# A change to a kernel

A Trainium2 kernel in Tile. Each change is traced through the code before it is run; then its result is given, and at the end why.

## The inputs

From the reference program:

~~~python
D_MODEL = 1024
BATCH = 1
SEQ = 1024
DEPTH = 2
N_MIXERS = 2
N_A_LAYERS = (DEPTH + 1) // 2
N_B_LAYERS = DEPTH // 2
RMS_EPS = 1e-6
LRU_WIDTH = D_MODEL
LRU_HEADS = 4
LRU_BLOCK = LRU_WIDTH // LRU_HEADS
CONV_WIDTH = 4
LRU_C = 8.0
RWKV_HEAD = 64
RWKV_HEADS = D_MODEL // RWKV_HEAD
DECAY_LORA = 64
AAA_LORA = 64
GATE_LORA = 128
RWKV_GN_EPS = 64e-5
MEM_LEN = 256
MEM_HEADS = 4
MEM_HEAD_DIM = D_MODEL // MEM_HEADS
D_FF = 4 * D_MODEL
kernel_name = "hybrid_rglru_rwkv7_memxattn"
~~~

The reference program's inputs, by name, type and shape:

~~~text
x: float32 [1, 1024, 1024]
mem: float32 [1, 256, 1024]
ln_gains: float32 [2, 6, 1024]
mem_norm: float32 [1024]
a_conv_w: float32 [1, 4, 1024]
a_conv_b: float32 [1, 1024]
a_w_in: float32 [1, 1024, 2048]
a_b_in: float32 [1, 2048]
a_gate_w: float32 [1, 2, 4, 256, 256]
a_gate_b: float32 [1, 2, 4, 256]
a_lambda: float32 [1, 1024]
a_w_out: float32 [1, 1024, 1024]
a_b_out: float32 [1, 1024]
b_mu: float32 [1, 6, 1024]
b_w_rkv: float32 [1, 3, 1024, 1024]
b_w0: float32 [1, 1024]
b_w1: float32 [1, 1024, 64]
b_w2: float32 [1, 64, 1024]
b_a0: float32 [1, 1024]
b_a1: float32 [1, 1024, 64]
b_a2: float32 [1, 64, 1024]
b_g1: float32 [1, 1024, 128]
b_g2: float32 [1, 128, 1024]
b_k_k: float32 [1, 1024]
b_k_a: float32 [1, 1024]
b_r_k: float32 [1, 16, 64]
b_gn_g: float32 [1, 1024]
b_gn_b: float32 [1, 1024]
b_w_o: float32 [1, 1024, 1024]
c_w_q: float32 [2, 1024, 1024]
c_w_kv: float32 [2, 1024, 2048]
c_w_o: float32 [2, 1024, 1024]
m_w_up: float32 [2, 1024, 4096]
m_w_down: float32 [2, 4096, 1024]
~~~

## The kernel

This version passes the check below. Parts that the changes do not touch are left out, as marked.

~~~python
from contextlib import ExitStack
import concourse.bass as bass
import concourse.tile as tile
from concourse import mybir
from concourse.masks import make_identity
F32 = mybir.dt.float32
F32R = mybir.dt.float32r
AF = mybir.ActivationFunctionType
ALU = mybir.AluOpType
AX = mybir.AxisListType
PSUM = bass.MemoryType.PSUM
DRAM = bass.MemoryType.DRAM
BUFS = {"u": 38, "wr": 4}
D = 1024
KT = 8
EPS = 1e-6
class Nothing:
    def __getattr__(self, name):
        return self
    def __getitem__(self, key):
        return self
    def __call__(self, *a, **k):
        return self
    def __iter__(self):
        return iter([self, self])
class Net:
    def __init__(self, ctx, tc, I, plan=None):
        self.rec = plan is None
        self.plan = [] if self.rec else plan
        self.taken = self.loaded = self.split_done = 0
        self.raws, self.parts = {}, {}
# ... lines 32 to 34 left out
        if self.rec:
            self.tc = self.nc = self.ctx = Nothing()
            ctx = tc = Nothing()
        else:
            self.tc, self.nc, self.ctx = tc, tc.nc, ctx
        self.cpool = ctx.enter_context(tc.tile_pool(name="cp", bufs=1))
        self.up = ctx.enter_context(tc.tile_pool(name="up", bufs=1))
        self.zp = ctx.enter_context(tc.tile_pool(name="zp", bufs=1))
        self.sp = ctx.enter_context(tc.tile_pool(name="sp", bufs=24))
        self.pstack = None
        self.psum_layout(4, 0)
        self.dp = ctx.enter_context(tc.tile_pool(name="dp", bufs=1, space=DRAM))
# ... lines 47 to 53 left out
    def nm(self, s):
        self.n += 1
        return f"{s}{self.n}"
    def const(self, shape, name):
        return self.cpool.tile(shape, F32, name=name, tag=name)
    def unit(self, dt=F32, tag="u"):
        return self.up.tile([128, 1024], dt, name=self.nm(tag), tag=tag, bufs=BUFS[tag])
    def big(self, dt=F32):
        return self.zp.tile([128, 8, 1024], dt, name=self.nm("z"), tag="z")
    def halves(self, t):
        return t.rearrange("p (h k) t -> p h (k t)", h=2).rearrange("p h (k t) -> p h k t", t=512)
    def small(self, n=4):
        return self.sp.tile([128, 4], F32, name=self.nm("s"), tag="s")[:, :n]
    def psum_layout(self, two, one):
        if self.rec:
            self.pp = self.pq = Nothing()
            return
        if self.pstack is not None:
            self.pstack.close()
        self.pstack = self.ctx.enter_context(ExitStack())
        pool = lambda n, b: self.pstack.enter_context(self.tc.tile_pool(name=self.nm(n), bufs=b, space=PSUM))
        self.pp = pool("pp", two)
        self.pq = pool("pq", one) if one else None
    def psum(self):
        return self.pp.tile([128, 1024], F32, name=self.nm("p"), tag="p")
    def bank(self):
        return self.pq.tile([128, 512], F32, name=self.nm("q"), tag="q")
    def dram(self, shape):
        n = self.nm("d")
        return self.dp.tile(shape, F32, name=n, tag=n)
# ... lines 84 to 86 left out
        def add(name, ap, n):
            rows.append((name, ap.rearrange("a (k p) -> (a k) p", p=128), n * 8))
# ... lines 89 to 109 left out
        def flush():
            nonlocal batch, start
            t = self.unit()
            o = 0
            for ap, n in batch:
                nc.sync.dma_start(t[o:o + n, 0:128], ap)
                o += n
            p = self.psum()
            nc.tensor.transpose(p[:, :o], t[:o, 0:128], self.ident[:o, :o])
            nc.vector.tensor_copy(self.colt[:, start:start + o], p[:, :o])
            start += o
            batch = []
# ... lines 122 to 128 left out
    def col(self, name, k):
        i = self.coli[name] + k
        return self.colt[:, i:i + 1]
    def colv(self, name, n=8):
        i = self.coli[name]
        return self.colt[:, i:i + n]
    def bcast(self, row):
        t = self.unit()
        self.nc.sync.dma_start(t, row.partition_broadcast(128))
        return t
    def split(self, src, h=None, l=None, view=None):
        h = self.unit(F32R) if h is None else h
        l = self.unit(F32R) if l is None else l
        hv, lv = (h, l) if view is None else (view(h), view(l))
        self.nc.scalar.copy(hv, src)
        self.nc.vector.tensor_sub(lv, src, hv)
        return h, l
# ... lines 146 to 162 left out
    def take(self, desc):
# ... lines 164 to 174 left out
        self.advance(i)
        return self.parts.pop(i)
    def advance(self, i):
        while self.split_done < min(self.loaded, i + 1 + self.depth):
            j = self.split_done
            self.parts[j] = self.split(self.raws.pop(j))
            self.split_done += 1
    def wf(self, w, f):
        return self.take(("f", w[:, f * 128:f * 128 + 128]))
    def wk(self, rows):
        return self.take(("k", rows if isinstance(rows, list) else [rows]))
    def mm3(self, o, a, b, first, last):
        ah, al = a
        bh, bl = b
        mm = self.nc.tensor.matmul
        mm(o, ah, bh, start=first, stop=False)
        mm(o, ah, bl, start=False, stop=False)
        mm(o, al, bh, start=False, stop=last)
    def rstd(self, src, junk, n=D, eps=EPS):
        nc = self.nc
        ss = self.small(1)
        nc.scalar.activation(junk, src, AF.Square, accum_out=ss)
        v = self.small(1)
        nc.gpsimd.tensor_scalar(v, ss, 1.0 / n, eps, ALU.mult, ALU.add)
        r = self.small(1)
        nc.gpsimd.tensor_tensor(r, v, self.nhalf[:, :1], ALU.pow)
        return r
    def prenorm_tile(self, x):
        o = self.unit()
        r = self.rstd(x, o)
        self.nc.vector.tensor_scalar(o, x, r, None, ALU.mult)
        return o
    def half(self, n=512):
        m = 1024 // n
        h = [self.unit(F32R) for _ in range(KT // m)]
        l = [self.unit(F32R) for _ in range(KT // m)]
        at = lambda t, k: t[k // m][:, (k % m) * n:(k % m) * n + n]
        return [(at(h, k), at(l, k)) for k in range(KT)]
    def transpose_in(self, xs, g, raw=None):
        nc = self.nc
        n = 128 * len(xs)
        dst = self.half(n)
        for k in range(KT):
# ... lines 218 to 223 left out
            h, l = dst[k]
            nc.scalar.activation(h, o, AF.Copy, scale=gc)
            nc.vector.scalar_tensor_tensor(l, o, gc, h, ALU.mult, ALU.subtract)
            if raw is not None:
                nc.scalar.activation(raw[:, k, :], o, AF.Copy, scale=gc)
        return dst
    def fphase(self, w, fs, x, evac):
        for i in range(0, len(fs), 2):
            pair = fs[i:i + 2]
            ws = [self.wf(w, f) for f in pair]
            ps = [self.psum() for _ in pair]
            for hf in range(2):
                for (wh, wl), p in zip(ws, ps):
                    for k in range(KT):
                        ks = slice(k * 128, k * 128 + 128)
                        s = slice(hf * 512, hf * 512 + 512)
                        self.mm3(p[:, s], (wh[:, ks], wl[:, ks]), x[hf][k],
                                 k == 0, k == KT - 1)
            for f, p in zip(pair, ps):
                evac(f, p)
    def tphase(self, rows, z, post):
        zs = {}
        def zsplit(tt):
            if tt < 8:
                zs[tt] = self.split(z[:, :, tt * 128:tt * 128 + 128], view=lambda t: t.rearrange("p (k t) -> p k t", t=128))
        zsplit(0)
        ws = [self.wk(r) for r in rows]
        zsplit(1)
        for tt in range(8):
            zsplit(tt + 2)
            zh, zl = zs.pop(tt)
            p = self.psum()
            for k in range(KT):
# ... lines 257 to 262 left out
    def tail(self, grow, xsrc, xdst, nextg, raw=None, last=False):
        nc = self.nc
        gb = self.bcast(grow)
        st = {"xs": []}
        xt = []
        rawt = None if raw is None else self.halves(raw)
        def post(tt, src):
            o = self.unit()
# ... lines 271 to 276 left out
            if last:
                return
            st["xs"].append(self.prenorm_tile(x))
            if tt % 4 == 3:
                xt.append(self.transpose_in(st["xs"], nextg, None if raw is None else rawt[:, tt // 4]))
                st["xs"] = []
        return post, xt if raw is None else (rawt, xt)
    def head(self, x, g, raw=None):
        xt = []
        rawt = None if raw is None else self.halves(raw)
        for hf in range(2):
            xs = []
            for i in range(4):
                t = self.unit()
                self.nc.sync.dma_start(t, x[(hf * 4 + i) * 128:(hf * 4 + i) * 128 + 128, :])
                xs.append(self.prenorm_tile(t))
            xt.append(self.transpose_in(xs, g, None if raw is None else rawt[:, hf]))
        return xt if raw is None else (rawt, xt)
    def lncol(self, layer, i):
        return self.coli["ln"] + (layer * 6 + i) * 8
    def rglru_cols(self):
# ... lines 298 to 301 left out
        nc.scalar.activation(a, lam, AF.Abs)
        nc.scalar.activation(a, a, AF.Exp, scale=-1.0)
        nc.scalar.activation(b, a, AF.Ln, bias=1.0)
        nc.vector.tensor_scalar(c, lam, -1.0, 0.0, ALU.mult, ALU.max)
# ... lines 306 to 309 left out
    def rglru(self, xt, post):
# ... lines 311 to 316 left out
        def u_head(hd):
            def evac(f, p):
                k = f - 8
                u = self.unit()
                nc.scalar.activation(u, p, AF.Identity, bias=self.col("b_in", f))
                c = self.unit()
                cw = lambda tap: self.col("conv_w", tap * 8 + k)
                nc.vector.tensor_scalar(c, u, cw(3), self.col("conv_b", k), ALU.mult, ALU.add)
                for s in (1, 2, 3):
                    nc.vector.scalar_tensor_tensor(c[:, s:], u[:, :1024 - s], cw(3 - s), c[:, s:], ALU.mult, ALU.add)
                conv[k] = (c, *self.split(c))
            self.fphase(w_in, [8 + 2 * hd, 9 + 2 * hd], xt, evac)
        def g_head(hd):
            wh, wl = self.take(("g", I["a_gate_w"][0, :, hd]))
            for j in range(2):
                k = 2 * hd + j
                t = []
                for g in range(2):
                    p = self.psum()
                    for hf in range(2):
                        s = slice(hf * 512, hf * 512 + 512)
                        for i in range(2):
                            o = (g * 2 + i) * 256 + j * 128
                            _, ch, cl = conv[2 * hd + i]
                            self.mm3(p[:, s], (wh[:, o:o + 128], wl[:, o:o + 128]), (ch[:, s], cl[:, s]), i == 0, i == 1)
                    y = self.unit()
                    nc.scalar.activation(y, p, AF.Tanh, bias=self.gbh[:, g * 8 + k:g * 8 + k + 1], scale=0.5)
                    t.append(y)
                t1, t2 = t
                sc = self.sp2[:, k:k + 1]
                nc.scalar.activation(t1, t1, AF.Tanh, bias=sc, scale=sc)
                q = self.unit()
                nc.vector.tensor_scalar(q, t1, 1.0, None, ALU.add)
# ... lines 350 to 359 left out
        def y_tiles(fs):
            def evac(f, p):
                y = self.unit()
                nc.scalar.activation(y, p, AF.Gelu_apprx_tanh, bias=self.col("b_in", f))
                ys[f] = y
            self.fphase(w_in, fs, xt, evac)
        def mix(f):
            nc.vector.tensor_mul(z[:, f, :], ys.pop(f), hs.pop(f))
        for hd in range(4):
            u_head(hd)
# ... lines 370 to 376 left out
        def post_b(tt, p):
            t = self.unit()
            nc.vector.tensor_add(t, p, bb)
            post(tt, t)
        w = I["a_w_out"][0]
        self.tphase([w[k * 128:k * 128 + 128, :] for k in range(KT)], z, post_b)
    def memkv(self, layer):
# ... lines 384 to 392 left out
        for q in range(2):
# ... lines 394 to 399 left out
            kt.append(self.split(p))
        ps = [self.psum() for _ in range(2)]
        for k in range(KT):
            wh, wl = self.wk(w[k * 128:k * 128 + 128, 1024:2048])
            for mt in range(2):
                ms = slice(mt * 128, mt * 128 + 128)
                for n in range(2):
                    s = slice(n * 512, n * 512 + 512)
                    self.mm3(ps[mt][:, s], (mt_[k][0][:, ms], mt_[k][1][:, ms]), (wh[:, s], wl[:, s]), k == 0, k == KT - 1)
        vt = [self.split(p) for p in ps]
        return kt, vt
    def xattn(self, layer, xt, post):
        nc, I = self.nc, self.I
        q = {}
        def evac(f, p):
            q[f] = self.split(p)
# ... lines 416 to 418 left out
        def scores(hd, hf):
# ... lines 420 to 434 left out
            for i in range(4):
                s = slice(i * 256, i * 256 + 256)
                nc.scalar.activation(e[:, s], p[:, s], AF.Exp, bias=mx[:, i:i + 1], scale=1.0 / 16.0, accum_out=sm[:, i:i + 1])
            nc.vector.reciprocal(sm, sm)
            for i in range(4):
# ... lines 440 to 442 left out
        def flip(e):
            p = self.psum()
            for mt in range(2):
                for i in range(4):
                    nc.tensor.transpose(p[:, mt * 512 + i * 128:mt * 512 + i * 128 + 128],
                                        e[:, i * 256 + mt * 128:i * 256 + mt * 128 + 128], self.ident)
            return self.split(p)
        def values(hd, hf, pt):
            ph, pl = pt
            p = self.psum()
            for j in range(2):
                c = slice(hd * 256 + j * 128, hd * 256 + j * 128 + 128)
                for mt in range(2):
                    s = slice(mt * 512, mt * 512 + 512)
                    vh, vl = vt[mt]
                    self.mm3(p[:, j * 512:j * 512 + 512], (vh[:, c], vl[:, c]), (ph[:, s], pl[:, s]), mt == 0, mt == 1)
            nc.scalar.copy(z[:, 2 * hd:2 * hd + 2, hf * 512:hf * 512 + 512], p.rearrange("p (j t) -> p j t", t=512))
        steps = [(hd, hf) for hd in range(4) for hf in range(2)]
        es, pts = {}, {}
        for i in range(len(steps) + 2):
            if i < len(steps):
                es[i] = scores(*steps[i])
            if 1 <= i <= len(steps):
                pts[i - 1] = flip(es.pop(i - 1))
            if i >= 2:
                values(*steps[i - 2], pts.pop(i - 2))
        w = I["c_w_o"][layer]
        self.tphase([w[k * 128:k * 128 + 128, :] for k in range(KT)], z, post)
    def mlp(self, layer, xt, acc, post, late=None):
        nc, I = self.nc, self.I
        up, down = I["m_w_up"][layer], I["m_w_down"][layer]
        NC = 16
        def do_up(c):
            out = []
            def evac(f, p):
                r = self.unit()
                nc.scalar.activation(r, p, AF.Relu)
                nc.scalar.activation(r, r, AF.Square)
                out.append(self.split(r))
            self.fphase(up, [2 * c, 2 * c + 1], xt, evac)
            return out
        def do_down(c, r2):
            ws = [self.wk(down[(2 * c + j) * 128:(2 * c + j) * 128 + 128, :]) for j in range(2)]
            for tt in range(8):
# ... lines 487 to 494 left out
                if c == 0:
                    nc.scalar.copy(acc[:, tt, :], p)
                else:
                    nc.vector.tensor_add(acc[:, tt, :], acc[:, tt, :], p)
                if c == NC - 1:
                    post(tt, acc[:, tt, :])
        prev = do_up(0)
        for c in range(NC):
            nxt = do_up(c + 1) if c + 1 < NC else None
            if late is not None and c == NC - 2:
                late()
            do_down(c, prev)
            prev = nxt
LC = 0.5 * 0.6065306597126334
# ... lines 509 to 531 left out
    for h in range(2):
        r = slice(h * 64, h * 64 + 64)
        nc.gpsimd.affine_select(self.mask1[r, 0:64], self.mask1[r, 0:64], pattern=[[1, 64]], base=0,
                                channel_multiplier=-1, compare_op=ALU.is_ge, fill=0.0)
        nc.gpsimd.affine_select(self.mask2[r, :], self.mask2[r, :], pattern=[[1, 64]], base=-1,
                                channel_multiplier=-1, compare_op=ALU.is_ge, fill=0.0)
    self.db = c([128, 256], "db")
    self.pc = c([128, 128], "pc")
    self.ones = c([128, 128], "ones")
    nc.gpsimd.memset(self.ones, 0.0)
    for h in range(2):
        nc.gpsimd.memset(self.ones[h * 64:h * 64 + 64, h * 64:h * 64 + 64], 1.0)
def rwkv_make_mix(self, X, i):
    nc = self.nc
    h = [self.unit(F32R) for _ in range(KT)]
    l = [self.unit(F32R) for _ in range(KT)]
    for k in range(KT):
        m = self.unit()
        mv = m.rearrange("p (h t) -> p h t", h=2)
        nc.scalar.activation(mv, X[:, :, k, :], AF.Copy, scale=self.omu[:, i * 8 + k:i * 8 + k + 1])
        mu = self.col("mu", i * 8 + k)
        nc.vector.scalar_tensor_tensor(mv[:, :, 1:], X[:, :, k, :511], mu, mv[:, :, 1:], ALU.mult, ALU.add)
        nc.vector.scalar_tensor_tensor(m[:, 512:513], X[:, 0, k, 511:512], mu, m[:, 512:513], ALU.mult, ALU.add)
        self.split(m, h[k], l[k])
    return [[(h[k][:, s], l[k][:, s]) for k in range(KT)] for s in (slice(0, 512), slice(512, 1024))]
def rwkv_lora_weights(self, parts):
    nc = self.nc
    raw = self.unit()
    rv = raw.rearrange("p (k c) -> p k c", c=128)
    now, prev = self.unit(), self.unit()
    o = 0
    for w, mu, n in parts:
        cs = slice(o, o + n)
        nc.sync.dma_start(rv[:, :, cs], w.rearrange("(k p) c -> p k c", p=128))
        i = self.coli["mu"] + mu * 8
        for dst, m in ((now, self.omu[:, mu * 8:mu * 8 + 8]), (prev, self.colt[:, i:i + 8])):
            nc.vector.tensor_tensor(dst.rearrange("p (k c) -> p k c", c=128)[:, :, cs], rv[:, :, cs],
                                    m.unsqueeze(2).broadcast_to([128, 8, n]), ALU.mult)
        o += n
    return [self.split(t) for t in (prev, now)]
def rwkv_early(self):
    rwkv_consts(self)
    I = self.I
    return rwkv_lora_weights(self, [(I["b_w1"][0], 1, 64), (I["b_a1"][0], 4, 64)])
def rwkv(self, X, xt, lw_wa, post):
    nc, I = self.nc, self.I
    mm = nc.tensor.matmul
    hgd = self.dram([128, 1024])
    Vd = self.dram([1024, 2, 8, 64])
    MVd = self.dram([16, 128, 8, 128])
    STd = self.dram([16, 128, 8, 128])
    XTd = self.dram([16, 128, 8, 64])
    G1d, G2d = (self.dram([128, 8, 1024]) for _ in range(2))
    rT, Ad, Pd, IPd, PRd = (self.dram([1024, 1024]) for _ in range(5))
    Ld = self.dram([8, 2, 2, 16, 32, 32])
    Xd = self.dram([8, 2, 2, 16, 32, 32])
    Xnd = self.dram([8, 2, 2, 16, 32, 32])
    def lora_in(lw, finish):
        ps = [self.psum() for _ in range(2)]
        for hf in range(2):
            s = slice(hf * 512, hf * 512 + 512)
            for (wh, wl), p in zip(lw, ps):
                for k in range(KT):
                    ks = slice(k * 128, k * 128 + 128)
                    self.mm3(p[:, s], (wh[:, ks], wl[:, ks]), xt[hf][k], k == 0, k == KT - 1)
        sh = self.unit()
        nc.scalar.copy(sh, ps[0])
        hid = self.unit()
        nc.vector.tensor_copy(hid[:, 0:1], ps[1][:, 0:1])
        nc.vector.tensor_add(hid[:, 1:], ps[1][:, 1:], sh[:, :1023])
        finish(hid)
        return hid
    def fin_wa(h):
        nc.scalar.activation(h[0:64, :], h[0:64, :], AF.Tanh)
    def fin_g(h):
        nc.scalar.activation(h, h, AF.Tanh, scale=0.5)
        nc.vector.tensor_scalar(h, h, 0.5, 0.5, ALU.mult, ALU.add)
    hwa = self.split(lora_in(lw_wa, fin_wa))
    lw_g = rwkv_lora_weights(self, [(I["b_g1"][0], 5, 128)])
    hg = lora_in(lw_g, fin_g)
    nc.sync.dma_start(hgd, hg)
    raw = self.unit()
    nc.sync.dma_start(raw[0:64, :], I["b_w2"][0])
    nc.sync.dma_start(raw[64:128, :], I["b_a2"][0])
    wa2 = self.split(raw)
    d01 = self.unit()
    nc.gpsimd.memset(d01, 1.0)
    nc.gpsimd.memset(d01[:, ::64], 0.0)
    xr = rwkv_make_mix(self, X, 0)
    Ps = {}
    def decay(f):
        cs = slice(f * 128, f * 128 + 128)
        c1 = lambda t: t[:, f:f + 1]
        pw, pa = self.psum(), self.psum()
        for p, r in ((pw, slice(0, 64)), (pa, slice(64, 128))):
            for hf in range(2):
                s = slice(hf * 512, hf * 512 + 512)
                self.mm3(p[:, s], (wa2[0][r, cs], wa2[1][r, cs]), (hwa[0][r, s], hwa[1][r, s]), True, True)
        lw = self.unit()
        nc.scalar.activation(lw, pw, AF.Tanh, bias=c1(self.w0h), scale=0.5)
        a = self.unit()
        nc.scalar.activation(a, pa, AF.Tanh, bias=c1(self.a0h), scale=0.5)
        nc.vector.tensor_scalar(lw, lw, -LC, -LC, ALU.mult, ALU.add)
        nc.vector.tensor_scalar(a, a, 0.5, 0.5, ALU.mult, ALU.add)
        nc.sync.dma_start(Ad[cs, :], a)
        cu = self.unit()
        nc.vector.tensor_tensor_scan(cu, d01, lw, 0.0, ALU.mult, ALU.add)
        P = lw
        nc.scalar.activation(P, cu, AF.Exp)
        nc.scalar.activation(cu, cu, AF.Exp, scale=-1.0)
        nc.sync.dma_start(Pd[cs, :], P)
        nc.sync.dma_start(IPd[cs, :], cu)
        nc.gpsimd.tensor_copy(self.pc.rearrange("p (c q) -> p c q", q=8)[:, :, f], P[:, 63::64])
        Ps[f] = P
    def evac_r(f, p):
        t = self.unit()
        nc.scalar.copy(t, p)
        nc.sync.dma_start(rT[f * 128:f * 128 + 128, :], t)
        r = self.unit()
        nc.vector.tensor_mul(r, Ps.pop(f), p)
        nc.sync.dma_start(MVd[:, :, f, 64:128].rearrange("c p t -> p c t"), r.rearrange("p (c t) -> p c t", t=64))
    for f in range(8):
        decay(f)
        self.fphase(I["b_w_rkv"][0, 0], [f], xr, evac_r)
    self.psum_layout(2, 4)
    xk = rwkv_make_mix(self, X, 2)
    mts = {}
    st_k = {}
    ch = lambda t: t.rearrange("p (c t) -> p c t", t=64)
    def prep(f, pk):
        cs = slice(f * 128, f * 128 + 128)
        c1 = lambda t: t[:, f:f + 1]
        P, IP, a, r = (self.unit() for _ in range(4))
        for t, d in ((a, Ad), (r, rT), (P, Pd), (IP, IPd)):
            nc.sync.dma_start(t, d[cs, :])
        kk = self.unit()
        nc.scalar.activation(kk, pk, AF.Copy, scale=self.col("k_k", f))
        kp = self.unit()
        nc.vector.tensor_scalar(kp, a, self.col("k_a", f), c1(self.kam), ALU.mult, ALU.add)
        nc.vector.tensor_mul(kp, kp, pk)
        sq = self.unit()
        nc.scalar.activation(sq, kk, AF.Square)
        nc.vector.scalar_tensor_tensor(r, r, self.col("r_k", f), kp, ALU.mult, ALU.mult)
        at = self.unit()
        nc.vector.scalar_tensor_tensor(ch(at)[:, :, 1:], ch(kk)[:, :, 1:], -1.0, ch(P)[:, :, :63], ALU.mult, ALU.mult)
        nc.vector.tensor_scalar(at[:, ::64], kk[:, ::64], -1.0, None, ALU.mult)
        nc.sync.dma_start(MVd[:, :, f, 0:64].rearrange("c p t -> p c t"), ch(at))
        nc.vector.tensor_mul(a, a, kk)
        nc.vector.tensor_mul(a, a, IP)
        nc.vector.tensor_mul(kp, kp, IP)
        for h in range(2):
            rs = slice(h * 64, h * 64 + 64)
            ob, ok = (0, 64) if h == 0 else (64, 0)
            nc.sync.dma_start(STd[:, rs, f, ob:ob + 64].rearrange("c p t -> p c t"), ch(a)[rs])
            nc.sync.dma_start(STd[:, rs, f, ok:ok + 64].rearrange("c p t -> p c t"), ch(kp)[rs])
        nc.sync.dma_start(PRd[cs, :], r)
        st_k[f] = sq, a, at
    def gram(f):
        sq, a, at = st_k.pop(f)
        ps = self.bank()
        for tt in range(8):
            ts = slice(tt * 128, tt * 128 + 128)
            mm(ps[:, tt * 2:tt * 2 + 2], sq[:, ts], self.ind, start=True, stop=True)
        d2 = self.sp.tile([128, 16], F32, name=self.nm("d2"), tag="d2", bufs=3)
        nc.vector.tensor_scalar(d2.rearrange("p (h t) -> p h t", h=2), ps[:, 0:16].rearrange("p (t h) -> p h t", h=2), 1e-24, None, ALU.max)
        nc.vector.reciprocal(d2, d2)
        for par in range(2):
            for h in range(2):
                nc.sync.dma_start(self.db[h * 64:h * 64 + 64, f * 16 + par * 8:f * 16 + par * 8 + 8],
                                  d2[par * 64:par * 64 + 64, h * 8:h * 8 + 8])
        mt = self.unit()
        dv = self.db[:, f * 16:f * 16 + 16].rearrange("p (a t) -> p t a", a=2)
        for e in range(2):
            pg = self.bank()
            for c in range(8):
                s = slice(c * 64, c * 64 + 64)
                sc = slice(e * 512 + c * 64, e * 512 + c * 64 + 64)
                for h in range(2):
                    rs = slice(h * 64, h * 64 + 64)
                    mm(pg[rs, s], a[rs, sc], at[rs, sc], start=True, stop=True)
            nc.vector.tensor_tensor(mt[:, e * 512:e * 512 + 512].rearrange("p (t a i) -> p t a i", a=2, i=64),
                                    pg.rearrange("p (t a i) -> p t a i", a=2, i=64),
                                    dv[:, e * 4:e * 4 + 4].unsqueeze(3).broadcast_to([128, 4, 2, 64]), ALU.mult)
        for h in range(2):
            for b in range(2):
                rs = slice(h * 64 + b * 32, h * 64 + b * 32 + 32)
                nc.sync.dma_start(Ld[f, h, b].rearrange("c s t -> s c t"), ch(mt)[rs, :, b * 32:b * 32 + 32])
        mts[f] = mt
    def solve(q):
        L = self.unit()
        nc.sync.dma_start(L, Ld[2 * q:2 * q + 2].rearrange("q h b c s t -> (q h b c) (s t)"))
        Lv = L.rearrange("p (s t) -> p s t", t=32)
        xt_ = self.unit()
        nc.gpsimd.memset(xt_, 0.0)
        nc.gpsimd.memset(xt_[:, ::33], 1.0)
        xv_ = xt_.rearrange("p (j t) -> p j t", t=32)
        tmp = self.unit()
        for s in range(31):
            n, m = s + 1, 31 - s
            tv = tmp[:, :n * m].rearrange("p (j t) -> p j t", t=m)
            nc.vector.tensor_tensor(tv, xv_[:, 0:n, s:s + 1].broadcast_to([128, n, m]),
                                    Lv[:, s:s + 1, s + 1:].broadcast_to([128, n, m]), ALU.mult)
            nc.vector.tensor_tensor(xv_[:, 0:n, s + 1:], xv_[:, 0:n, s + 1:], tv, ALU.add)
        nc.vector.tensor_copy(tmp.rearrange("p (s j) -> p s j", j=32), xt_.rearrange("p (j s) -> p s j", s=32))
        nc.sync.dma_start(Xd[2 * q:2 * q + 2].rearrange("q h b c s t -> (q h b c) (s t)"), xt_)
        nc.sync.dma_start(Xnd[2 * q:2 * q + 2].rearrange("q h b c s t -> (q h b c) (s t)"), tmp)
    def merge(q):
        for f in (2 * q, 2 * q + 1):
            XT = self.unit()
            nc.gpsimd.memset(XT, 0.0)
            XN = self.unit()
            xc = ch(XT)
            for h in range(2):
                for b in range(2):
                    rs = slice(h * 64 + b * 32, h * 64 + b * 32 + 32)
                    nc.sync.dma_start(xc[rs, :, b * 32:b * 32 + 32], Xd[f, h, b].rearrange("c s t -> s c t"))
                nc.sync.dma_start(XN[h * 64:h * 64 + 32, 0:512].rearrange("p (c t) -> p c t", t=32),
                                  Xnd[f, h, 0].rearrange("c s t -> s c t"))
            mc = ch(mts.pop(f))
            r0 = [slice(h * 64, h * 64 + 32) for h in range(2)]
            r1 = [slice(h * 64 + 32, h * 64 + 64) for h in range(2)]
            ps = self.bank()
            for c in range(16):
                s = slice(c * 32, c * 32 + 32)
                for h in range(2):
                    mm(ps[r1[h], s], mc[r0[h], c, 32:64], XN[r0[h], s], start=True, stop=True, tile_position=(h * 64, h * 64 + 32))
            for h in range(2):
                nc.scalar.copy(XN[r1[h], 512:1024], ps[r1[h], :])
            ps = self.bank()
            for c in range(16):
                s = slice(c * 32, c * 32 + 32)
                for h in range(2):
                    mm(ps[r0[h], s], XN[r1[h], 512 + c * 32:544 + c * 32], xc[r1[h], c, 32:64],
                       start=True, stop=True, tile_position=(h * 64 + 32, h * 64))
            for h in range(2):
                nc.scalar.copy(xc[r0[h], :, 32:64], ps[r0[h], :].rearrange("p (c t) -> p c t", t=32))
            nc.sync.dma_start(XTd[:, :, f, :].rearrange("c p t -> p c t"), xc)
    def after(f):
        if 0 <= f < 8:
            gram(f)
            if f % 2 == 1:
                solve(f // 2)
        if f >= 3 and f % 2 == 1 and f // 2 - 1 < 4:
            merge(f // 2 - 1)
    for f in range(8):
        self.fphase(I["b_w_rkv"][0, 1], [f], xk, prep)
        after(f - 1)
    xv = rwkv_make_mix(self, X, 3)
    after(7)
    lowr = self.big(F32R)
    raw = self.unit()
    nc.sync.dma_start(raw, hgd)
    hg = self.split(raw, lowr[:, 0, :], lowr[:, 1, :])
    raw = self.unit()
    nc.sync.dma_start(raw, I["b_g2"][0])
    g2 = self.split(raw, lowr[:, 2, :], lowr[:, 3, :])
    def evac_v(f, p):
        cs = slice(f * 128, f * 128 + 128)
        vt = self.unit()
        nc.scalar.copy(vt, p)
        pr = self.unit()
        nc.sync.dma_start(pr, PRd[cs, :])
        vk = self.unit()
        for e in range(2):
            pt = self.bank()
            for i in range(4):
                tt = e * 4 + i
                nc.tensor.transpose(pt[:, i * 128:i * 128 + 128], vt[:, tt * 128:tt * 128 + 128], self.ident)
            nc.scalar.copy(vk[:, e * 512:e * 512 + 512], pt)
        for h in range(2):
            nc.sync.dma_start(Vd[:, h, f, :].rearrange("(t p) i -> p t i", p=128),
                              vk.rearrange("p (t h i) -> p h t i", h=2, i=64)[:, h])
        g1 = self.unit()
        for e in range(2):
            s = slice(e * 512, e * 512 + 512)
            bp = self.bank()
            mm(bp, self.ones, pr[:, s], start=True, stop=True)
            nc.vector.tensor_mul(vt[:, s], vt[:, s], bp)
            gp = self.bank()
            self.mm3(gp, (g2[0][:, cs], g2[1][:, cs]), (hg[0][:, s], hg[1][:, s]), True, True)
            nc.scalar.activation(g1[:, s], gp, AF.Copy, scale=self.col("gn_g", f))
            nc.vector.scalar_tensor_tensor(vt[:, s], vt[:, s], self.col("gn_b", f), gp, ALU.add, ALU.mult)
        for src, dst in ((g1, G1d), (vt, G2d)):
            for h in range(2):
                nc.sync.dma_start(dst[(f % 2) * 64:(f % 2) * 64 + 64, (f // 2) * 2 + h, :], src[h * 64:h * 64 + 64, :])
    for f in range(8):
        self.fphase(I["b_w_rkv"][0, 2], [f], xv, evac_v)
        if f == 0:
            after(9)
    z = self.big()
    svv = lambda t: t.rearrange("p (q h i) -> p q h i", q=8, h=2)
    hr = [slice(0, 64), slice(64, 128)]
    heads = [(q, h) for q in range(4) for h in range(2)]
    cst, gs = {}, [None]
    mvb = [[self.unit()[:, 0:768].rearrange("p (q h w) -> p q h w", q=2, h=2) for _ in range(4)] for _ in range(2)]
    for b in mvb:
        for mv in b:
            for h in range(2):
                nc.gpsimd.memset(mv[hr[1 - h], :, h, :], 0.0)
    def load(c):
        if c >= 16:
            return
        ct = slice(c * 64, c * 64 + 64)
        st, sv, xu = (self.unit() for _ in range(3))
        nc.sync.dma_start(st, STd[c].rearrange("p q t -> p (q t)"))
        pcc = self.pc[:, c * 8:c * 8 + 8].unsqueeze(2)
        mvs = mvb[c % 2]
        for h in range(2):
            nc.sync.dma_start(svv(sv)[hr[1 - h], :, h, :], Vd[ct, h])
        nc.sync.dma_start(xu[:, 0:512].rearrange("p (q t) -> p q t", t=64), XTd[c])
        if c % 2 == 0:
            gs[0] = [self.unit().rearrange("p (k t) -> p k t", t=128) for _ in range(2)]
            for t, d in zip(gs[0], (G1d, G2d)):
                nc.sync.dma_start(t, d[:, :, c * 64:c * 64 + 128])
        cst[c] = dict(st=st, sv=sv, xu=xu, gs=gs[0], mvs=mvs, pcc=pcc, gts=[])
    def load_mv(c):
        if c >= 16:
            return
        mvs, pcc = cst[c]["mvs"], cst[c]["pcc"]
        for g, mv in enumerate(mvs):
            for h in range(2):
                qs = slice(2 * g, 2 * g + 2)
                nc.sync.dma_start(mv[hr[h], :, h, 0:128], MVd[c, hr[h], qs, :])
                if c < 15:
                    nc.gpsimd.tensor_tensor(mv[hr[h], :, h, 128:192], self.id64[hr[h]].unsqueeze(1).broadcast_to([64, 2, 64]),
                                            pcc[hr[h], qs].broadcast_to([64, 2, 64]), ALU.mult)
    def scan_gram(c, groups):
        if c >= 16:
            return
        s = cst[c]
        for g in groups:
            gt = self.unit()[:, 0:768].rearrange("p (q h w) -> p q h w", q=2, h=2)
            pg = self.psum()
            pv = pg.rearrange("p (h x) -> p h x", h=2)[:, :, 0:384].rearrange("p h (q w) -> p q h w", q=2)
            mv = s["mvs"][g]
            for pp in range(2):
                pr = 2 * g + pp
                for h in range(2):
                    mm(pv[:, pp, h, :], s["st"][:, pr * 128:pr * 128 + 128], mv[:, pp, h, :], start=True, stop=True)
            for h in range(2):
                o = hr[1 - h]
                nc.vector.tensor_tensor(gt[o, :, h, 0:64], pv[o, :, h, 0:64],
                                        self.mask2[o].unsqueeze(1).broadcast_to([64, 2, 64]), ALU.mult)
                nc.scalar.copy(gt[hr[h], :, h, 0:64], mv[hr[h], :, h, 0:64])
            nc.vector.tensor_tensor(gt[:, :, :, 64:192], pv[:, :, :, 64:192],
                                    self.mask1.unsqueeze(1).unsqueeze(1).broadcast_to([128, 2, 2, 128]), ALU.mult)
            s["gts"].append(gt)
    def post_chunk(c):
        s = cst.pop(c)
        y = s["y"]
        yv = y[:, 0:512].rearrange("p (q i) -> p q i", i=64)
        y2 = y[:, 512:1024].rearrange("p (q i) -> p q i", i=64)
        b8 = lambda t: t.unsqueeze(2).broadcast_to([128, 8, 64])
        sm = lambda: self.sp.tile([128, 8], F32, name=self.nm("g8"), tag="g8", bufs=8)
        mean, var, rs_ = sm(), sm(), sm()
        nc.vector.tensor_reduce(mean, yv, op=ALU.add, axis=AX.X)
        nc.gpsimd.tensor_scalar(mean, mean, 1.0 / 64, 0.0, ALU.mult, ALU.add)
        nc.vector.tensor_tensor(yv, yv, b8(mean), ALU.subtract)
        nc.scalar.activation(y2, yv, AF.Square)
        nc.vector.tensor_reduce(var, y2, op=ALU.add, axis=AX.X)
        nc.gpsimd.tensor_scalar(var, var, 1.0 / 64, 64e-5, ALU.mult, ALU.add)
        nc.gpsimd.tensor_tensor(rs_, var, self.nhalf[:, :8], ALU.pow)
        nc.vector.tensor_tensor(yv, yv, b8(rs_), ALU.mult)
        return y, s["gs"]
    def flip_out(c, yg):
        y, (g1, g2) = yg
        p = self.bank()
        for q in range(4):
            nc.tensor.transpose(p[:, q * 128:q * 128 + 128], y[:, q * 128:q * 128 + 128], self.ident)
        o = z[:, :, c * 64:c * 64 + 64]
        t = slice((c % 2) * 64, (c % 2) * 64 + 64)
        nc.vector.tensor_mul(o, p.rearrange("p (k t) -> p k t", t=64), g1[:, :, t])
        nc.gpsimd.tensor_add(o, o, g2[:, :, t])
# ... lines 905 to 907 left out
    for h in range(2):
        nc.gpsimd.memset(svv(cst[0]["sv"])[hr[h], :, h, :], 0.0)
    scan_gram(0, range(4))
    pend = None
    for c in range(16):
# ... lines 913 to 917 left out
        dbv = self.db[:, 0:128].rearrange("p (q a t) -> p q a t", a=2, t=8)[:, :, c % 2, c // 2:c // 2 + 1]
        gt_of = lambda q: gts[q // 2][:, q % 2]
        W, U, S, wsb = [], [], [], []
        y = self.unit()
        yp = self.bank()
        Y = yp.rearrange("p (q i) -> p q i", i=64)
        for m in range(2):
# ... lines 925 to 927 left out
            for q, h in heads:
                mm(W[m][hr[h], q, :], gt_of(m * 4 + q)[:, h, 0:64], svv(sv)[:, m * 4 + q, h, :], start=True, stop=True)
            w_ = y[:, 512 + m * 256:768 + m * 256].rearrange("p (q i) -> p q i", i=64)
            nc.scalar.copy(w_, W[m])
            wsb.append(w_)
            for q, h in heads:
                mm(Y[hr[h], m * 4 + q, :], mvs[(m * 4 + q) // 2][:, q % 2, h, 64:128], svv(sv)[:, m * 4 + q, h, :],
                   start=(m == 0 and q == 0), stop=False)
            if c < 15:
                for h in range(2):
                    nc.gpsimd.tensor_tensor(pcs[hr[h], m * 4:m * 4 + 4, :], svv(sv)[hr[h], m * 4:m * 4 + 4, h, :],
                                            pcc[hr[h], m * 4:m * 4 + 4].broadcast_to([64, 4, 64]), ALU.mult)
        load_mv(c + 2)
        scan_gram(c + 1, (0, 1))
        for m in range(2):
            qs = slice(m * 4, m * 4 + 4)
            for q, h in heads:
                mm(U[m][hr[h], q, :], xtc[hr[h], m * 4 + q, :], wsb[m][hr[h], q, :], start=True, stop=True)
            for h in range(2):
                nc.vector.tensor_tensor(svv(sv)[hr[h], qs, h, :], U[m][hr[h]], dbv[hr[h], qs].broadcast_to([64, 4, 64]), ALU.mult)
        scan_gram(c + 1, (2,))
        if c < 15:
            for m in range(2):
                qs = slice(m * 4, m * 4 + 4)
                for q, h in heads:
                    mm(S[m][hr[h], q, :], gt_of(m * 4 + q)[:, h, 128:192], svv(sv)[:, m * 4 + q, h, :], start=True, stop=True)
                for h in range(2):
                    nc.vector.tensor_add(svv(cst[c + 1]["sv"])[hr[h], qs, h, :], pcs[hr[h], qs, :], S[m][hr[h]])
        scan_gram(c + 1, (3,))
        for m in range(2):
            for q, h in heads:
                mm(Y[hr[h], m * 4 + q, :], gt_of(m * 4 + q)[:, h, 64:128], svv(sv)[:, m * 4 + q, h, :], start=False,
                   stop=(m == 1 and q == 3))
        nc.scalar.copy(y[:, 0:512], yp)
        s["y"] = y
# ... lines 963 to 973 left out
def network(net, I, out):
    x = [I["x"][0]] + [net.dram([1024, 1024]) for _ in range(5)] + [out[0]]
    early = []
    g = lambda l, i: I["ln_gains"][l, i]
    xt = net.head(x[0], net.lncol(0, 0))
    post, nxt = net.tail(g(0, 1), x[0], x[1], net.lncol(0, 2))
    net.rglru(xt, post)
    for l in range(2):
# ... lines 982 to 988 left out
        if l == 0:
            post, nxt = net.tail(g(0, 5), x[2], x[3], net.lncol(1, 0), raw=acc)
        else:
            post, nxt = net.tail(g(1, 5), x[5], x[6], None, last=True)
        net.mlp(l, xt, acc, post, (lambda: early.append(rwkv_early(net))) if l == 0 else None)
def kernel(**inputs):
    import numpy as np
# ... lines 996 to 999 left out
    for name in inputs:
        a = np.ascontiguousarray(inputs[name])
        arrays["in_" + name] = a
        I[name] = nc.dram_tensor("in_" + name, a.shape, mybir.dt.from_np(a.dtype), kind="ExternalInput").ap()
    out = nc.dram_tensor("out", (1, 1024, 1024), F32, kind="ExternalOutput").ap()
# ... lines 1005 to 1012 left out
~~~

## The check

Each version is built for the chip and then run in the instruction-level simulator with its race detector on. The run must end, and the outputs must be finite and agree with the reference within bounds. A version can fail by a data race, a semaphore race, a deadlock, NaN or inf, wrong values, a read of memory that it has not written, or a refusal by the build. The simulator fills memory that was never written with NaN and refuses most reads of bytes that still belong to an earlier tile. Tile gives a tile its slot at its first write; tiles of one tag take their slots in the order in which the code first writes them, while other ready work may be reordered; a deadlock over slots is found when the kernel is built.

## Change 1, to the kernel above

~~~diff
--- before.py
+++ after.py
@@ -578,11 +578,10 @@
     mm = nc.tensor.matmul
     hgd = self.dram([128, 1024])
     Vd = self.dram([1024, 2, 8, 64])
-    MVd = self.dram([16, 128, 8, 128])
-    STd = self.dram([16, 128, 8, 128])
     XTd = self.dram([16, 128, 8, 64])
     G1d, G2d = (self.dram([128, 8, 1024]) for _ in range(2))
-    rT, Ad, Pd, IPd, PRd = (self.dram([1024, 1024]) for _ in range(5))
+    rT, Ad, Cd, PRd, MVa, MVr, STb, STk = (self.dram([1024, 1024]) for _ in range(8))
+    Mod = self.dram([8, 2, 32, 16, 32])
     Ld = self.dram([8, 2, 2, 16, 32, 32])
     Xd = self.dram([8, 2, 2, 16, 32, 32])
     Xnd = self.dram([8, 2, 2, 16, 32, 32])
@@ -637,10 +636,8 @@
         cu = self.unit()
         nc.vector.tensor_tensor_scan(cu, d01, lw, 0.0, ALU.mult, ALU.add)
         P = lw
+        nc.sync.dma_start(Cd[cs, :], cu)
         nc.scalar.activation(P, cu, AF.Exp)
-        nc.scalar.activation(cu, cu, AF.Exp, scale=-1.0)
-        nc.sync.dma_start(Pd[cs, :], P)
-        nc.sync.dma_start(IPd[cs, :], cu)
         nc.gpsimd.tensor_copy(self.pc.rearrange("p (c q) -> p c q", q=8)[:, :, f], P[:, 63::64])
         Ps[f] = P
     def evac_r(f, p):
@@ -649,21 +646,23 @@
         nc.sync.dma_start(rT[f * 128:f * 128 + 128, :], t)
         r = self.unit()
         nc.vector.tensor_mul(r, Ps.pop(f), p)
-        nc.sync.dma_start(MVd[:, :, f, 64:128].rearrange("c p t -> p c t"), r.rearrange("p (c t) -> p c t", t=64))
+        nc.sync.dma_start(MVr[f * 128:f * 128 + 128, :], r)
     for f in range(8):
         decay(f)
         self.fphase(I["b_w_rkv"][0, 0], [f], xr, evac_r)
     self.psum_layout(2, 4)
     xk = rwkv_make_mix(self, X, 2)
-    mts = {}
     st_k = {}
     ch = lambda t: t.rearrange("p (c t) -> p c t", t=64)
     def prep(f, pk):
         cs = slice(f * 128, f * 128 + 128)
         c1 = lambda t: t[:, f:f + 1]
-        P, IP, a, r = (self.unit() for _ in range(4))
-        for t, d in ((a, Ad), (r, rT), (P, Pd), (IP, IPd)):
+        a, IP, r = (self.unit() for _ in range(3))
+        for t, d in ((a, Ad), (IP, Cd), (r, rT)):
             nc.sync.dma_start(t, d[cs, :])
+        P = self.unit()
+        nc.scalar.activation(P, IP, AF.Exp)
+        nc.scalar.activation(IP, IP, AF.Exp, scale=-1.0)
         kk = self.unit()
         nc.scalar.activation(kk, pk, AF.Copy, scale=self.col("k_k", f))
         kp = self.unit()
@@ -675,15 +674,12 @@
         at = self.unit()
         nc.vector.scalar_tensor_tensor(ch(at)[:, :, 1:], ch(kk)[:, :, 1:], -1.0, ch(P)[:, :, :63], ALU.mult, ALU.mult)
         nc.vector.tensor_scalar(at[:, ::64], kk[:, ::64], -1.0, None, ALU.mult)
-        nc.sync.dma_start(MVd[:, :, f, 0:64].rearrange("c p t -> p c t"), ch(at))
+        nc.sync.dma_start(MVa[cs, :], at)
         nc.vector.tensor_mul(a, a, kk)
         nc.vector.tensor_mul(a, a, IP)
         nc.vector.tensor_mul(kp, kp, IP)
-        for h in range(2):
-            rs = slice(h * 64, h * 64 + 64)
-            ob, ok = (0, 64) if h == 0 else (64, 0)
-            nc.sync.dma_start(STd[:, rs, f, ob:ob + 64].rearrange("c p t -> p c t"), ch(a)[rs])
-            nc.sync.dma_start(STd[:, rs, f, ok:ok + 64].rearrange("c p t -> p c t"), ch(kp)[rs])
+        nc.sync.dma_start(STb[cs, :], a)
+        nc.sync.dma_start(STk[cs, :], kp)
         nc.sync.dma_start(PRd[cs, :], r)
         st_k[f] = sq, a, at
     def gram(f):
@@ -716,7 +712,7 @@
             for b in range(2):
                 rs = slice(h * 64 + b * 32, h * 64 + b * 32 + 32)
                 nc.sync.dma_start(Ld[f, h, b].rearrange("c s t -> s c t"), ch(mt)[rs, :, b * 32:b * 32 + 32])
-        mts[f] = mt
+            nc.sync.dma_start(Mod[f, h], ch(mt)[h * 64:h * 64 + 32, :, 32:64])
     def solve(q):
         L = self.unit()
         nc.sync.dma_start(L, Ld[2 * q:2 * q + 2].rearrange("q h b c s t -> (q h b c) (s t)"))
@@ -747,14 +743,14 @@
                     nc.sync.dma_start(xc[rs, :, b * 32:b * 32 + 32], Xd[f, h, b].rearrange("c s t -> s c t"))
                 nc.sync.dma_start(XN[h * 64:h * 64 + 32, 0:512].rearrange("p (c t) -> p c t", t=32),
                                   Xnd[f, h, 0].rearrange("c s t -> s c t"))
-            mc = ch(mts.pop(f))
+                nc.sync.dma_start(XN[h * 64:h * 64 + 32, 512:1024].rearrange("p (c t) -> p c t", t=32), Mod[f, h])
             r0 = [slice(h * 64, h * 64 + 32) for h in range(2)]
             r1 = [slice(h * 64 + 32, h * 64 + 64) for h in range(2)]
             ps = self.bank()
             for c in range(16):
                 s = slice(c * 32, c * 32 + 32)
                 for h in range(2):
-                    mm(ps[r1[h], s], mc[r0[h], c, 32:64], XN[r0[h], s], start=True, stop=True, tile_position=(h * 64, h * 64 + 32))
+                    mm(ps[r1[h], s], XN[r0[h], 512 + c * 32:544 + c * 32], XN[r0[h], s], start=True, stop=True, tile_position=(h * 64, h * 64 + 32))
             for h in range(2):
                 nc.scalar.copy(XN[r1[h], 512:1024], ps[r1[h], :])
             ps = self.bank()
@@ -766,18 +762,15 @@
             for h in range(2):
                 nc.scalar.copy(xc[r0[h], :, 32:64], ps[r0[h], :].rearrange("p (c t) -> p c t", t=32))
             nc.sync.dma_start(XTd[:, :, f, :].rearrange("c p t -> p c t"), xc)
-    def after(f):
-        if 0 <= f < 8:
-            gram(f)
-            if f % 2 == 1:
-                solve(f // 2)
-        if f >= 3 and f % 2 == 1 and f // 2 - 1 < 4:
-            merge(f // 2 - 1)
     for f in range(8):
         self.fphase(I["b_w_rkv"][0, 1], [f], xk, prep)
-        after(f - 1)
+        if f:
+            gram(f - 1)
+        if f in (4, 7):
+            solve(f // 4 - 1 + f // 7)
     xv = rwkv_make_mix(self, X, 3)
-    after(7)
+    gram(7)
+    merge(0)
     lowr = self.big(F32R)
     raw = self.unit()
     nc.sync.dma_start(raw, hgd)
@@ -816,8 +809,10 @@
                 nc.sync.dma_start(dst[(f % 2) * 64:(f % 2) * 64 + 64, (f // 2) * 2 + h, :], src[h * 64:h * 64 + 64, :])
     for f in range(8):
         self.fphase(I["b_w_rkv"][0, 2], [f], xv, evac_v)
-        if f == 0:
-            after(9)
+        if f in (0, 2):
+            solve(2 + f // 2)
+        if f in (1, 3, 5):
+            merge(1 + f // 2)
     z = self.big()
     svv = lambda t: t.rearrange("p (q h i) -> p q h i", q=8, h=2)
     hr = [slice(0, 64), slice(64, 128)]
@@ -833,7 +828,11 @@
             return
         ct = slice(c * 64, c * 64 + 64)
         st, sv, xu = (self.unit() for _ in range(3))
-        nc.sync.dma_start(st, STd[c].rearrange("p q t -> p (q t)"))
+        stv = st.rearrange("p (q w t) -> p q w t", q=8, w=2)
+        chunk = lambda d, h: d.rearrange("(q p) t -> p q t", p=128)[hr[h], :, ct]
+        for h in range(2):
+            nc.sync.dma_start(stv[hr[h], :, h, :], chunk(STb, h))
+            nc.sync.dma_start(stv[hr[h], :, 1 - h, :], chunk(STk, h))
         pcc = self.pc[:, c * 8:c * 8 + 8].unsqueeze(2)
         mvs = mvb[c % 2]
         for h in range(2):
@@ -851,7 +850,9 @@
         for g, mv in enumerate(mvs):
             for h in range(2):
                 qs = slice(2 * g, 2 * g + 2)
-                nc.sync.dma_start(mv[hr[h], :, h, 0:128], MVd[c, hr[h], qs, :])
+                for w, d in ((0, MVa), (1, MVr)):
+                    nc.sync.dma_start(mv[hr[h], :, h, w * 64:w * 64 + 64],
+                                      d.rearrange("(q p) t -> p q t", p=128)[hr[h], qs, c * 64:c * 64 + 64])
                 if c < 15:
                     nc.gpsimd.tensor_tensor(mv[hr[h], :, h, 128:192], self.id64[hr[h]].unsqueeze(1).broadcast_to([64, 2, 64]),
                                             pcc[hr[h], qs].broadcast_to([64, 2, 64]), ALU.mult)
~~~

### Trace

1. Hunks in diff order.
 - DRAM names: `MVd`, `STd`, `Pd`, `IPd` go; `Cd`, `MVa`, `MVr`, `STb`, `STk` (each [1024,1024]) and `Mod` [8,2,32,16,32] come.
 - `decay`: stores `cu` to `Cd`; the in-place `Exp` with scale -1 and the two stores go.
 - `evac_r`: `r` goes to `MVr` rows f*128..f*128+127.
 - `prep`: loads `a`, `IP` (from `Cd`), `r`; computes `P` and `IP` with ACT; stores `at`, `a`, `kp` as plain rows.
 - `gram`: stores a block of `mt` to `Mod[f, h]`; `mts` goes.
 - `merge`: loads `Mod[f, h]` into `XN[.., 512:1024]` and uses that as stationary operand.
 - Schedule of `gram`, `solve`, `merge` rewritten.
 - `load` and `load_mv`: strided reads from the new row layouts.

2. Names. The tuple `rT, Ad, Cd, PRd, MVa, MVr, STb, STk` has eight targets and `range(8)`. Among printed lines, `Pd`, `IPd`, `MVd`, `STd` and `mts` have no remaining use after the hunks. A few scan lines are left out (905-907, 913-917, 925-927, 963-973); nothing is inferred from them.

3. Decay arithmetic. `cu` is written by the scan, then `nc.sync.dma_start(Cd[cs, :], cu)` reads it and `nc.scalar.activation(P, cu, AF.Exp)` reads it. `P = lw` aliases `lw`, whose last reader is the scan, and Tile orders that write after it. Is `cu` overwritten while the store is in flight? The in-place `Exp` is gone, so nothing writes `cu` again until its slot is released, and the release depends on all accessors, the store included.

4. Prep arithmetic. `IP` receives `Cd[cs,:]` = cumulative log decay. `activation(P, IP, AF.Exp)` gives exp(cu); then `activation(IP, IP, AF.Exp, scale=-1.0)` gives exp(-cu). The order matters: were the second first, P would be wrong. Both are on ACT, and Tile tracks the write-after-read on `IP`, so P reads the log value. Later readers `ch(P)[:, :, :63]` and `tensor_mul(a, a, IP)` see the same quantities as the former `Pd` and `IPd`. `Cd` rows f*128.. are written by `decay(f)` for all eight f before the K phase.

5. First writes in prep: `a`, `IP`, `r` by DMA, then `P` by ACT, then `kk`, `kp`, `sq`, `at`. The live count is 8 as before. Does the late `P` form a slot cycle? For its data its producer needs only the `IP` load, which stands earlier in code order, and the live count is unchanged, so the late `P` adds no wait that points forward.

6. ST layout. The old writer put `a` at column 0 for h=0 and 64 for h=1, and `kp` at the other half. New: `stv = st.rearrange("p (q w t) -> p q w t", q=8, w=2)`, 8*2*64 = 1024. h=0: partitions 0:64, w=0 from `STb`, w=1 from `STk`. h=1: partitions 64:128, w=1 from `STb`, w=0 from `STk`. This equals the old placement. All four (half, w) regions are filled, so the matmul operand `s["st"][:, pr*128:...]` holds no unwritten bytes.

7. Indices of `chunk`. `d.rearrange("(q p) t -> p q t", p=128)[hr[h], :, ct]` takes row q*128+p, columns c*64..c*64+63. The writer put `STb[f*128+p, c*64+t]` from `a[p, c*64+t]`. First trip c=0 takes columns 0:64; c=7 takes 448:512; c=15 takes 960:1024, inside 1024. Shapes [64,8,64] match on both sides. The SBUF destination has partition in dim 0 and later steps inside the row, which is what the Trainium skill's page on DMA demands of an SBUF-side pattern.

8. MV layout. `mv[hr[h], :, h, w*64:w*64+64]` is [64,2,64]; the source with `qs` = 2g..2g+1 is [64,2,64]. w=0 takes `MVa` (`at`, formerly columns 0:64), w=1 takes `MVr` (`r`, formerly 64:128). For g=3, q=6,7 reach rows 768..1023. Equal to the old data. `MVr` is filled in the R phase and `MVa` in the K phase, both before the scan; the DRAM tiles are pool tiles, so their read-after-write is tracked.

9. Mod round trip. In `gram`, inside `for h`, `Mod[f, h]` [32,16,32] receives `ch(mt)[h*64:h*64+32, :, 32:64]`, also [32,16,32]; element (s,c,t). In `merge`, `XN[h*64:h*64+32, 512:1024]` viewed as p,c,t gives block c at 512+c*32. The new operand `XN[r0[h], 512 + c*32:544 + c*32]` therefore equals the old `mc[r0[h], c, 32:64]`. For c=15 it is 992:1024, in range.

10. Is the `XN` upper half overwritten too early? `nc.scalar.copy(XN[r1[h], 512:1024], ps[r1[h], :])` writes partitions 32:64 and 96:128, while the Mod block lies in 0:32 and 64:96. The second matmul reads `XN[r1[h], ...]`, written by that copy. Disjoint rows, each read with its own writer. Stationary and moving operand both start at h*64, matching `tile_position=(h*64, h*64+32)`; fp32 as before.

11. Schedule by hand, K phase: f=1 gram(0); f=4 gram(3), then solve(4//4-1+0)=solve(0), needing grams 0,1; f=7 gram(6), then solve(1-1+1)=solve(1), needing grams 2,3. After the loop: gram(7), merge(0), with solve(0) done. V phase: f=0 solve(2) (grams 4,5 done); f=1 merge(1); f=2 solve(3) (grams 6,7 done); f=3 merge(2); f=5 merge(3). All four solves precede their merges, and every `Ld`, `Xd`, `Xnd` and `Mod` row has its writer earlier in code. `XTd` is complete before the scan.

12. Slots of tag "u" (38). Formerly K-phase `mt` tiles stayed until their merge; now each is released after its `Ld` and `Mod` stores. V phase now adds `solve`'s `L`, `xt_`, `tmp` (3), after `evac_v`'s tiles are finished in code order; merges need 2. Against K-phase `prep` with 16 mix tiles, 8 of its own and 3 of `st_k[f-1]`, V with 16 plus 4 or 3 is smaller. The prefetch depth is left out, but it adds alike in both phases. No rise, so no slot cycle arises.

13. Tag "z" with one buffer: `lowr = self.big(F32R)` needs X finished. X's last reader is the mix for `xv`, ahead of it. `merge(0)` and `gram(7)` touch neither. PSUM banks of `pq` (4): `gram`, `merge` and `evac_v` draw tiles one after another, each evacuated before the next need; `solve` draws none. Two row tiles of the merge write one bank but different quadrants (32:64 and 96:128), and the Trainium skill's page on PSUM reports different quadrants of one bank as clean.

14. Weighing. No index, order or slot check left a fault. The riskiest new access is the reuse of `XN[.., 512:1024]` for both the Mod block and the intermediate result; the row split `r0`/`r1` in the `scalar.copy` line closes it. The second is the change of `STb`/`STk` halves, closed by `stv[hr[h], :, 1 - h, :]`. The forecast is that the version runs through and agrees with the reference.

Verdict before the run: it passes the check (chance of passing: 90 in 100).

### Result

The version passed the check.

## Why change 1 passed

A near version produced NaN or inf:

~~~text
NonfiniteError: d1311_9014 has 16384 nan elements, 100%
~~~

From that version to this one:

~~~diff
--- before.py
+++ after.py
@@ -768,5 +768,5 @@
             gram(f - 1)
         if f in (4, 7):
-            solve(f // 2 - 2 + f // 7)
+            solve(f // 4 - 1 + f // 7)
     xv = rwkv_make_mix(self, X, 3)
     gram(7)
~~~

The likeliest place to break is the rewritten schedule: every `merge(q)` reads `Xd` and `Xnd` rows that only `solve(q)` writes, so each q must be solved before its merge.

In this version `solve(f // 4 - 1 + f // 7)` gives solve(0) at f=4 and solve(1) at f=7. The V loop gives `solve(2 + f // 2)`: solve(2) at f=0 and solve(3) at f=2. merge(0) follows `gram(7)`, and `merge(1 + f // 2)` gives merge(1), merge(2) and merge(3) at f=1, 3, 5. All of q = 0 to 3 are covered.

The near version's `solve(f // 2 - 2 + f // 7)` gives 0 at f=4 but 3-2+1 = 2 at f=7. solve(2) then runs twice and solve(1) never, so `Xd` and `Xnd` rows 2 and 3 stay unwritten when merge(1) reads them. The message's 16384 elements, 100% NaN, equals 16·32·32, one `Xd[f, h, b]` or `Xnd[f, h, 0]` block. Which block `d1311_9014` is, is likely one of these; the message does not say.

The deciding rule, from the code and the check: the simulator fills unwritten memory with NaN, and no wait can order a read behind a write that is never issued.

The trace in hindsight. The forecast was right. Step 11 decided it: it evaluated the index at f=4 and f=7, got solve(0) and solve(1), and checked that "All four solves precede their merges", which is exactly what the near version lacks. One step claims more than its source. Step 13 calls the two row tiles of the merge clean because they write different quadrants of one bank, but the PSUM page measured that for pairs of two different engines; for two TensorE writes it quotes that different row tiles may not access one bank at the same time. Those writes are the same in the kernel before the change, so this did not decide the result. The other steps hold. Recounted: eight DRAM names, eight tiles in `prep`, three in `st_k`, three in `solve`, two in `merge` at a time.

Step 12 rested on the left-out prefetch depth ("adds alike in both phases"), and step 13 on left-out lines for where X is made. The pass settles both for the build and simulator; the chip was not run. Step 14 ranked the `XN` reuse as riskiest and left the schedule out, though step 11 had closed it.

To carry over. When calls that fill DRAM scratch are rescheduled by an index formula, evaluate it at every trip and confirm that each index consumed later is produced exactly once, and earlier.
